# A change to a kernel

A Trainium2 kernel in Tile for eight cores. Each change is traced through the code before it is run; then its result is given, and at the end why.

## The inputs

From the reference program:

~~~python
D_MODEL = 2048
BATCH = 1
SEQ = 256
DEPTH = 1
HEAD_DIM = 128
A_HEADS = 12
DILATED_PATTERNS = ((128, 1), (512, 4), (2048, 16))
B_HEADS = 8
M_HEADS = 4
M_HEAD_DIM = 256
MEM_LEN = 256
A_WIDTH = A_HEADS * HEAD_DIM
B_WIDTH = B_HEADS * HEAD_DIM
M_WIDTH = M_HEADS * M_HEAD_DIM
N_BRANCH = 3
BLK = 128
REL_BUCKETS = 32
REL_MAX_DIST = 2048
EPS = 1e-6
IN_WIDTHS = (A_WIDTH, A_WIDTH, A_WIDTH, A_WIDTH,
             B_WIDTH, B_WIDTH, B_WIDTH, B_WIDTH, B_HEADS,
             M_WIDTH, M_WIDTH, N_BRANCH * D_MODEL)
IN_COLS = 4 * A_WIDTH + 4 * B_WIDTH + B_HEADS + 2 * M_WIDTH + N_BRANCH * D_MODEL
kernel_name = "hybrid_gated_dilated_fox_memory_block"
_drawn_inputs = setup_float32
def setup_float32(seed: int = 0) -> dict:
    key = jax.random.key(0)
    ks = jax.random.split(key, 20)
    f32 = jnp.float32
    def gain(k, shape):
        return 1.0 + 0.02 * jax.random.normal(k, shape, f32)
    return {
        "x": jax.random.normal(ks[0], (BATCH, SEQ, D_MODEL), f32),
        "mem": jax.random.normal(ks[1], (BATCH, MEM_LEN, D_MODEL), f32),
        "norm_g": gain(ks[2], (DEPTH, D_MODEL)),
        "mem_norm_g": gain(ks[3], (DEPTH, D_MODEL)),
        "w_in": jax.random.normal(ks[4], (DEPTH, D_MODEL, IN_COLS), f32) * D_MODEL ** -0.5,
        "b_forget": jnp.linspace(2.0, 6.0, B_HEADS, dtype=f32)[None]
                    + 0.1 * jax.random.normal(ks[5], (DEPTH, B_HEADS), f32),
        "b_gate": 0.02 * jax.random.normal(ks[6], (DEPTH, N_BRANCH, D_MODEL), f32),
        "rel_bias": 0.1 * jax.random.normal(ks[7], (REL_BUCKETS, A_HEADS), f32),
        "q_norm_a": gain(ks[8], (DEPTH, HEAD_DIM)),
        "k_norm_a": gain(ks[9], (DEPTH, HEAD_DIM)),
        "q_norm_b": gain(ks[10], (DEPTH, HEAD_DIM)),
        "k_norm_b": gain(ks[11], (DEPTH, HEAD_DIM)),
        "q_norm_m": gain(ks[12], (DEPTH, M_HEAD_DIM)),
        "k_norm_m": gain(ks[13], (DEPTH, M_HEAD_DIM)),
        "w_mem_kv": jax.random.normal(ks[14], (DEPTH, D_MODEL, 2 * M_WIDTH), f32) * D_MODEL ** -0.5,
        "w_proj_a": jax.random.normal(ks[15], (DEPTH, A_WIDTH, D_MODEL), f32) * A_WIDTH ** -0.5,
        "w_proj_b": jax.random.normal(ks[16], (DEPTH, B_WIDTH, D_MODEL), f32) * B_WIDTH ** -0.5,
        "w_proj_m": jax.random.normal(ks[17], (DEPTH, M_WIDTH, D_MODEL), f32) * M_WIDTH ** -0.5,
        "w_out": jax.random.normal(ks[18], (DEPTH, D_MODEL, D_MODEL), f32) * D_MODEL ** -0.5,
    }
def setup_float32(seed=0):
    import zlib
    import numpy as np
    out = dict(_drawn_inputs(seed))
    spreads = {}
    factors = {'norm_g': 8.0,
     'mem_norm_g': 8.0,
     'b_gate': 8.0,
     'rel_bias': 8.0,
     'q_norm_a': 8.0,
     'k_norm_a': 8.0,
     'q_norm_b': 8.0,
     'k_norm_b': 8.0,
     'q_norm_m': 8.0,
     'k_norm_m': 8.0}
    for name, (base, spread) in spreads.items():
        noise = np.random.default_rng([zlib.crc32(name.encode()), seed]).standard_normal(out[name].shape)
        drawn = base * np.exp(spread * noise) if base else spread * noise
        out[name] = __import__('jax').numpy.asarray(drawn.astype(out[name].dtype))
    for name, factor in factors.items():
        out[name] = (out[name] * factor).astype(out[name].dtype)
    return out
def setup_inputs():
    return {k: jnp.asarray(v).astype(jnp.bfloat16) for k, v in setup_float32(0).items()}
~~~

## The kernel

This version passes the check below.

~~~python
import math
import numpy as np
import ml_dtypes
from concourse import bass, mybir
from concourse.replica_groups import get_cc_xor_peer_info
BF = mybir.dt.bfloat16
HF = mybir.dt.float16
F32 = mybir.dt.float32
ALU = mybir.AluOpType
ACTF = mybir.ActivationFunctionType
AX = mybir.AxisListType
GROUPS = [list(range(8))]
NEG = -1.0e30
EPS = 1e-6
KT = 16
def input_shard_spec():
    return {}
def _bias_basis():
    d = 255 - np.arange(512)
    dc = np.maximum(d, 1).astype(np.float32)
    large = 16 + (np.log(dc / np.float32(16)) / np.float32(math.log(128)) * 16).astype(np.int32)
    bucket = np.where(d < 16, np.maximum(d, 0), np.minimum(large, 31))
    m = ((d >= 0) & (d <= 128)).astype(int) + ((d >= 0) & (d % 4 == 0)) + ((d >= 0) & (d % 16 == 0))
    out = np.zeros((34, 512), np.float32)
    for y in range(512):
        if m[y] > 0:
            out[bucket[y], y] = 1.0
    ln = np.where(m > 0, np.log(np.maximum(m, 1)), NEG).astype(np.float32)
    hi = ln.astype(ml_dtypes.bfloat16).astype(np.float32)
    out[32] = hi
    out[33] = np.where(m > 0, ln - hi, 0.0)
    return out.astype(ml_dtypes.bfloat16)
def kernel(tc, ins, outs):
    nc = tc.nc
    out = outs[0][0]
    x, mem = ins["x"][0], ins["mem"][0]
    w_in, w_kv = ins["w_in"][0], ins["w_mem_kv"][0]
    pid = nc.partition_id()
    r = pid % 2
    p = pid // 2
    def inline(name, arr):
        return nc.inline_tensor(arr.view(np.uint8), name=name).bitcast(BF)
    j = np.arange(128)[:, None]
    k = np.arange(128)[None, :]
    ident_d = inline("c_ident", np.eye(128, dtype=np.float32).astype(ml_dtypes.bfloat16))
    flip_d = inline("c_flip", np.eye(128, dtype=np.float32)[::-1].astype(ml_dtypes.bfloat16))
    tri = np.stack([j <= k, np.where(k <= j, 0.0, NEG)], axis=1).astype(np.float32)
    tri_d = inline("c_tri", tri.reshape(128, 256).astype(ml_dtypes.bfloat16))
    oh_d = inline("c_oh", _bias_basis())
    scr_f = nc.dram_tensor("scr_f", [3, 768], BF)
    from contextlib import ExitStack
    PE, ACT, DVE, POOL, SP = (
        mybir.EngineType.PE,
        mybir.EngineType.Activation,
        mybir.EngineType.DVE,
        mybir.EngineType.Pool,
        mybir.EngineType.SP,
    )
    with ExitStack() as es:
        pool = es.enter_context(tc.sbuf_pool(name="sbuf", bufs=1))
        acc = es.enter_context(tc.psum_pool(name="acc", bufs=4))
        tpp = es.enter_context(tc.psum_pool(name="tpp", bufs=2))
        att = es.enter_context(tc.psum_pool(name="att", bufs=2))
        es.enter_context(tc.manual_schedule(engines={PE, ACT, DVE, POOL, SP}))
        gp = nc.gpsimd
        def new_acc():
            return acc.tile([128, 512], F32, name="acc", tag="acc")
        def new_tp(dt):
            return tpp.tile([128, 1024], dt, name="tp", tag="tp")
        def new_att():
            return att.tile([128, 512], F32, name="att", tag="att")
        wv = w_in.rearrange("(kt p) c -> p kt c", p=128)
        kvv = w_kv.rearrange("(kt p) c -> p kt c", p=128)
        xv = x.rearrange("(t p) c -> p t c", p=128)
        memv = mem.rearrange("(t p) c -> p t c", p=128)
        xs = pool.tile([128, 2, 2048], BF, name="xs")
        ms = pool.tile([128, 2, 2048], BF, name="ms")
        tri = pool.tile([128, 5, 128], BF, name="tri")
        flip = pool.tile([128, 128], BF, name="flip")
        xres = pool.tile([128, 2, 256], BF, name="xres")
        RING = 14
        PACE = 3
        FREE = 12
        SLOT = 2304
        chunks = []
        loaded = {}
        def ring(nk, n, parts):
            chunks.append((nk, n, parts))
        def plain(f):
            chunks.append(f)
        def load_x(c):
            paced(nc.sync.dma_start(out=xs[:, :, c * 512 : (c + 1) * 512], in_=xv[:, :, c * 512 : (c + 1) * 512]))
        plain(lambda: load_x(0))
        offBF, offBS = r * 3072 + p * 256 + 6144, r * 1024 + p * 256 + 7168
        for c in range(4):
            if c < 3:
                plain(lambda c=c: load_x(c + 1))
            k0 = c * 4
            ring(
                4,
                512,
                [
                    (0, 256, lambda k0=k0: wv[:, k0 : k0 + 4, bass.ds(offBF, 256)]),
                    (256, 256, lambda k0=k0: wv[:, k0 : k0 + 4, bass.ds(offBS, 256)]),
                ],
            )
        offM = r * 1024 + p * 256 + 10240
        for h in range(2):
            ring(8, 264, [(0, 264, lambda h=h: wv[:, h * 8 : h * 8 + 8, bass.ds(offM, 264)])])
        def load_mem(h):
            paced(
                nc.sync.dma_start(
                    out=ms[:, :, h * 512 : h * 512 + 512], in_=memv[:, :, h * 512 : h * 512 + 512]
                )
            )
        plain(
            lambda: paced(
                nc.sync.dma_start(out=tri[:, 0:4:3, :], in_=tri_d[:, :].rearrange("p (a c) -> p a c", a=2))
            )
        )
        for h in range(4):
            plain(lambda h=h: load_mem(h))
        AK = ((0, 6), (6, 11), (11, 16))
        for off in (r * 4608 + p * 384, r * 1536 + p * 384 + 1536):
            for k0, k1 in AK:
                ring(k1 - k0, 384, [(0, 384, lambda k0=k0, k1=k1, off=off: wv[:, k0:k1, bass.ds(off, 384)])])
        for h in range(2):
            ring(8, 256, [(0, 256, lambda h=h: kvv[:, h * 8 : h * 8 + 8, bass.ds(r * 1024 + p * 256, 256)])])
        plain(lambda: paced(nc.sync.dma_start(out=flip[:], in_=flip_d[:, :])))
        for u in range(2):
            plain(
                lambda u=u: paced(
                    nc.sync.dma_start(
                        out=xres[:, :, u * 128 : u * 128 + 128], in_=xv[:, :, bass.ds(pid * 128 + u * 1024, 128)]
                    )
                )
            )
        GORD = (1, 0, 2)
        for b in GORD:
            for h in range(2):
                ring(
                    8,
                    256,
                    [(0, 256, lambda h=h, b=b: wv[:, h * 8 : h * 8 + 8, bass.ds(pid * 256 + (12296 + b * 2048), 256)])],
                )
        def wcols(name, k0, k1):
            return lambda: ins[name][0].rearrange("(kt p) c -> p kt c", p=128)[:, k0:k1, bass.ds(pid * 256, 256)]
        ring(8, 256, [(0, 256, wcols("w_proj_b", 0, 8))])
        ring(6, 256, [(0, 256, wcols("w_proj_a", 0, 6))])
        ring(6, 256, [(0, 256, wcols("w_proj_a", 6, 12))])
        ring(8, 256, [(0, 256, wcols("w_proj_m", 0, 8))])
        wo = ins["w_out"][0].rearrange("(kt p) c -> p kt c", p=128)
        for h in range(2):
            if h == 1:
                hold = len(chunks)
            ring(
                8,
                256,
                [
                    (u * 128, 128, lambda h=h, u=u: wo[:, h * 8 : h * 8 + 8, bass.ds(pid * 128 + u * 1024, 128)])
                    for u in range(2)
                ],
            )
        st = dict(next=0, issued=0, used=0, hold=hold)
        flight = []
        def paced(inst):
            if len(flight) >= FREE + PACE:
                tc.add_manual_dep(
                    inst.ins,
                    flight[-PACE].ins.name,
                    mybir.DependencyInfo(mybir.DependencyClass.Sync, mybir.DependencyReason.DATA),
                    reason="pace the weight stream",
                )
            if st.get("after"):
                tc.add_manual_dep(
                    inst.ins,
                    st["after"].ins.name,
                    mybir.DependencyInfo(mybir.DependencyClass.Sync, mybir.DependencyReason.DATA),
                    reason="the broadcast goes first",
                )
            flight.append(inst)
        def want():
            st["used"] += 1
            prefetch()
            return loaded[st["used"] - 1]
        def prefetch():
            while st["next"] < len(chunks) and st["next"] < st.get("hold", 10**6) and (st["issued"] < max(st["used"], 1) - 1 + RING or callable(chunks[st["next"]])):
                ch = chunks[st["next"]]
                st["next"] += 1
                if callable(ch):
                    ch()
                    continue
                nk, n, parts = ch
                tile = pool.tile([128, SLOT], BF, name="W", tag="W", bufs=RING)
                v = tile[:, 0 : nk * n].rearrange("p (k n) -> p k n", k=nk)
                cuts = (0, nk) if len(parts) > 1 else (0, nk // 2, nk)
                for o, w, f in parts:
                    for k0, k1 in zip(cuts, cuts[1:]):
                        paced(nc.sync.dma_start(out=v[:, k0:k1, o : o + w], in_=f()[:, k0:k1, :]))
                loaded[st["issued"]] = v
                st["issued"] += 1
        ident = pool.tile([128, 128], BF, name="ident")
        nc.scalar.dma_start(out=ident[:], in_=ident_d[:, :])
        sm = pool.tile([46, 128], BF, name="sm")
        nc.scalar.dma_start(out=sm[0:16, :], in_=ins["norm_g"][0].rearrange("(a b) -> a b", b=128))
        nc.scalar.preload_act_table_set("natural_log_exp_and_others")
        tab = pool.tile([34, 12], BF, name="tab")
        gp.memset(tab[:], 1.0)
        gp.dma_start(out=tab[0:32, :], in_=ins["rel_bias"][:, :])
        oh = pool.tile([34, 384], BF, name="oh")
        gp.dma_start(out=oh[:], in_=oh_d[:, bass.ds(128 - r * 128, 384)])
        bfb = pool.tile([128, 8], BF, name="bfb")
        gp.dma_start(out=bfb[:], in_=ins["b_forget"][0].partition_broadcast(128))
        gp.dma_start(out=sm[32:33, :], in_=ins["q_norm_a"][:, :])
        gp.dma_start(out=sm[33:34, :], in_=ins["k_norm_a"][:, :])
        gp.dma_start(out=sm[34:35, :], in_=ins["q_norm_b"][:, :])
        gp.dma_start(out=sm[35:36, :], in_=ins["k_norm_b"][:, :])
        gp.dma_start(out=sm[36:38, :], in_=ins["q_norm_m"][0].rearrange("(a b) -> a b", b=128))
        gp.dma_start(out=sm[38:40, :], in_=ins["k_norm_m"][0].rearrange("(a b) -> a b", b=128))
        gp.dma_start(out=sm[16:32, :], in_=ins["mem_norm_g"][0].rearrange("(a b) -> a b", b=128))
        for b in range(3):
            gp.dma_start(
                out=sm[40 + 2 * b : 42 + 2 * b, :],
                in_=ins["b_gate"][0, b, bass.ds(pid * 256, 256)].rearrange("(j c) -> j c", c=128),
            )
        eF = pool.tile([128, 2, 2, 8, 128], BF, name="eF")
        gp.memset(eF[:, :, :, 1:, :], 0.0)
        for blk, val in ((1, 1.0), (2, 0.0), (4, NEG)):
            gp.memset(tri[:, blk, :], val)
        SC = 32.0
        eps_x = pool.tile([128, 1], F32, name="eps_x")
        nc.vector.memset(eps_x[:], EPS / SC / SC)
        eps_h = pool.tile([128, 1], F32, name="eps_h")
        nc.vector.memset(eps_h[:], EPS)
        ones = pool.tile([128, 128], F32, name="ones")
        nc.vector.memset(ones[:], 1.0)
        warm = pool.tile([128, 512], BF, name="warm")
        nc.vector.memset(warm[:], 0.0)
        def rsqrt(name, ss, n, mul, eps):
            y = pool.tile([128, n], F32, name=f"rq_{name}")
            nc.scalar.activation(y[:], ss, ACTF.Ln, scale=mul, bias=eps[:])
            nc.scalar.activation(y[:], y[:], ACTF.Exp, scale=-0.5)
            return y
        wps = new_att()
        for _ in range(5):
            nc.tensor.matmul(wps[:], warm[:, 0:128], warm[:], start=True, stop=True)
        cols = pool.tile([128, 46], F32, name="cols")
        pst = new_tp(BF)
        nc.tensor.transpose(pst[:, 0:16], sm[0:16, :], ident[0:16, 0:16])
        nc.vector.tensor_scalar(cols[:, 0:16], pst[:, 0:16], 1.0 / SC, None, ALU.mult)
        identh = pool.tile([128, 128], HF, name="identh")
        nc.vector.tensor_copy(identh[:], ident[:])
        junk = pool.tile([128, 2048], BF, name="junk")
        xT = pool.tile([128, KT, 256], HF, name="xT")
        mT = pool.tile([128, KT, 256], HF, name="mT")
        def transposed(src, dst, gcol, c, h):
            ps = new_tp(BF)
            v = ps[:, 0:512].rearrange("p (k t) -> p k t", k=2)
            kt0 = c * 4 + 2 * h
            for kk in range(2):
                for t in range(2):
                    nc.tensor.transpose(
                        v[:, kk, t * 128 : t * 128 + 128],
                        src[:, t, (kt0 + kk) * 128 : (kt0 + kk) * 128 + 128],
                        ident[:],
                    )
            g = cols[:, gcol + kt0 : gcol + kt0 + 2].unsqueeze(2).to_broadcast([128, 2, 256])
            nc.vector.tensor_tensor(dst[:, kt0 : kt0 + 2, :], v, g, ALU.mult)
        G = {
            "a": pool.tile([128, 7, 384], HF, name="G_a"),
            "b": pool.tile([128, 7, 256], HF, name="G_b"),
            "m": pool.tile([128, 7, 256], HF, name="G_m"),
        }
        slotF = [0, 6]
        slotS = [1, 2]
        def evac(eng, dst, src, rs):
            if eng == "v":
                nc.vector.tensor_scalar(dst, src, rs, None, ALU.mult)
            else:
                nc.scalar.activation(dst, src, ACTF.Copy, scale=rs)
        def slot(nm, s):
            return G[nm][:, s, :]
        def exchange(nm):
            g = G[nm]
            with tc.collective(
                replica_groups=GROUPS, shared_outs=[g[:, 3:6, :]], sems=1, alternate_barrier_sems=True
            ) as cc:
                (recv,) = cc.sems
                for arm in tc.SwitchCoreId([mybir.EngineType.Pool], n=128):
                    peer = get_cc_xor_peer_info(arm.logical, 1, node_id_4=arm.node_id_4)
                    rr = arm.logical % 2
                    m = peer.peer_dma_mask
                    kw = dict(remote_sem=recv, pid=peer.peer_pid, routing_id=peer.peer_routing_id, dma_engine_mask=m)
                    cc.remote_dma(g[:, 3, :], g[:, 6 - 6 * rr, :], **kw)
                    cc.remote_dma(g[:, 4:6, :], g[:, 1:3, :], **kw)
                    cc.wait_inc(recv, 2 * m.bit_count(), acquire=[g[:, 3:6, :]])
        def broadcast(dst, src):
            with tc.collective(replica_groups=GROUPS, shared_outs=[dst], sems=1) as cc:
                inc = cc.remote_dma_broadcast_einops(dst, src, remote_sem=cc.sems[0], repeat="R p f -> S p R f")
                cc.wait_inc(cc.sems[0], inc, acquire=[dst])
        frow = pool.tile([3, 2, 384], BF, name="frow")
        T_A = pool.tile([128, 6, 256], BF, name="T_A")
        def bias_a():
            psf = new_att()
            tabm = pool.tile([34, 3], BF, name="tabm")
            nc.vector.tensor_copy(tabm[:], tab[:, bass.ds(p * 3, 3)])
            nc.tensor.matmul(psf[0:3, 0:384], tabm[:], oh[:], start=True, stop=True)
            nc.vector.tensor_copy(frow[:, 0, :], psf[0:3, 0:384])
            nc.vector.tensor_tensor(frow[:, 1, :], psf[0:3, 0:384], frow[:, 0, :], ALU.subtract)
        aB = [new_acc() for _ in range(2)]
        ssx = pool.tile([128, 2, 4], F32, name="ssx")
        def x_chunk(c):
            for h in range(2):
                transposed(xs, xT, 0, c, h)
            for t in range(2):
                nc.scalar.activation(
                    junk[:, 0:512], xs[:, t, c * 512 : c * 512 + 512], ACTF.Square, accum_out=ssx[:, t, c : c + 1]
                )
        def b_chunk(c):
            W = want()
            for kk in range(4):
                kt = c * 4 + kk
                for t in range(2):
                    nc.tensor.matmul(
                        aB[t][:], xT[:, kt, t * 128 : t * 128 + 128], W[:, kk, :], start=kt == 0, stop=kt == KT - 1
                    )
        prefetch()
        x_chunk(0)
        for c in range(1, 4):
            x_chunk(c)
            b_chunk(c - 1)
            if c == 3:
                bias_a()
        ssx2 = pool.tile([128, 2], F32, name="ssx2")
        nc.vector.tensor_reduce(ssx2[:], ssx[:], AX.X, ALU.add)
        rs_x = rsqrt("x", ssx2[:], 2, 1.0 / 2048 / SC / SC, eps_x)
        b_chunk(3)
        for t in range(2):
            evac("v", slot("b", slotF[t]), aB[t][:, 0:256], rs_x[:, t : t + 1])
            evac("s", slot("b", slotS[t]), aB[t][:, 256:512], rs_x[:, t : t + 1])
        exchange("b")
        gp.dma_start(out=scr_f[:, :], in_=frow[:].rearrange("h a y -> h (a y)"))
        def small_vectors():
            pst = new_tp(BF)
            nc.tensor.transpose(pst[:, 0:46], sm[:, :], ident[0:46, 0:46])
            nc.vector.tensor_scalar(cols[:, 16:32], pst[:, 16:32], 1.0 / SC, None, ALU.mult)
            nc.vector.tensor_copy(cols[:, 32:46], pst[:, 32:46])
            for i, (a, b, s) in enumerate(((32, 33, 128), (34, 35, 128), (36, 38, 256), (37, 39, 256))):
                nc.vector.scalar_tensor_tensor(
                    gqk[:, i : i + 1], cols[:, a : a + 1], 1.0 / math.sqrt(s), cols[:, b : b + 1], ALU.mult, ALU.mult
                )
            nc.vector.tensor_scalar(bgh[:], cols[:, 40:46], 0.5, None, ALU.mult)
        gqk = pool.tile([128, 4], F32, name="gqk")
        bgh = pool.tile([128, 6], F32, name="bgh")
        rbc = pool.tile([128, 256], F32, name="rbc")
        diag = pool.tile([128, 2, 128], F32, name="diag")
        def diag_of_rstd():
            for t in range(2):
                nc.vector.tensor_scalar(diag[:, t, :], ident[:], rs_x[:, t : t + 1], None, ALU.mult)
        def row_of_rstd():
            ps = new_att()
            for t in range(2):
                nc.tensor.matmul(ps[:, t * 128 : t * 128 + 128], ones[:], diag[:, t, :], start=True, stop=True)
            nc.vector.tensor_copy(rbc[:], ps[:, 0:256])
        lfe = pool.tile([128, 8, 32], BF, name="lfe")
        T_B = pool.tile([128, 2, 256], F32, name="T_B")
        def bias_b():
            lfm = pool.tile([128, 2, 2, 2], BF, name="lfm")
            lfe0 = lfe[:, 0, :].rearrange("p (a t h) -> p a t h", a=2, t=2)
            nc.vector.tensor_copy(lfm[:], lfe0[:, :, :, bass.ds(p * 2, 2)])
            mk = tri[:].rearrange("p b c -> p (b c)")[:, bass.ds(384 - r * 128, 256)]
            psc = new_att()
            for i in range(2):
                n = 0
                for t in range(2):
                    for a in range(2):
                        nc.tensor.matmul(
                            psc[:, i * 256 + t * 128 : i * 256 + 256],
                            lfm[:, a, t, i : i + 1].to_broadcast([128, 128]),
                            tri[:, 0 : 2 - t, :],
                            start=n == 0,
                            stop=n == 3,
                        )
                        n += 1
            nc.vector.tensor_tensor(
                T_B[:],
                mk.unsqueeze(1).to_broadcast([128, 2, 256]),
                psc[:].rearrange("p (h k) -> p h k", h=2),
                ALU.subtract,
            )
        everyO = {
            "a": pool.tile([128, 8, 3, 128], BF, name="eO_a"),
            "b": pool.tile([128, 8, 2, 128], BF, name="eO_b"),
            "m": pool.tile([128, 8, 2, 128], BF, name="eO_m"),
        }
        sent = {}
        coll = {}
        def send(dst, src, i):
            return coll["cc"].remote_dma_broadcast_einops(
                dst, src, remote_sem=coll["cc"].sems[i], repeat="R p f -> S p R f"
            )
        def attention(nm):
            g = G[nm]
            nch = 3 if nm == "a" else 2
            n = nch * 128
            nh = 1 if nm == "m" else nch
            dh = n // nh
            dk = dh // 128
            sq = pool.tile([128, 3 * n], HF, name="sq", tag="sq")
            gf = g[:, bass.ds(r * 3, 3), :].rearrange("p s n -> p (s n)")
            gz = g[:, bass.ds(r * 3 + 3, 1), :].squeeze(1)
            sqs = 1.0 / 64
            nc.scalar.activation(sq[:], gf, ACTF.Square, scale=sqs)
            yield
            ss = pool.tile([128, 3 * nh], F32, name=f"ssh_{nm}")
            nc.vector.tensor_reduce(ss[:], sq[:].rearrange("p (g d) -> p g d", d=dh), AX.X, ALU.add)
            rs = rsqrt(nm, ss[:], 3 * nh, 1.0 / dh / sqs / sqs, eps_h)
            yield
            kn = pool.tile([128, 3, n], HF, name=f"kn_{nm}")
            nc.vector.tensor_tensor(
                kn[:].rearrange("p s (h d) -> p (s h) d", d=dh),
                gf.rearrange("p (g d) -> p g d", d=dh),
                rs[:].unsqueeze(2).to_broadcast([128, 3 * nh, dh]),
                ALU.mult,
            )
            yield
            gi = {"a": 0, "b": 1, "m": 2}[nm]
            qT = pool.tile([128, nch, 128], HF, name=f"qT_{nm}")
            kT = pool.tile([128, nch, 256], HF, name=f"kT_{nm}")
            ps = new_tp(HF)
            for c in range(nch):
                nc.tensor.transpose(ps[:, c * 128 : c * 128 + 128], kn[:, 0, c * 128 : c * 128 + 128], identh[:])
            if nm == "m":
                for c in range(2):
                    nc.vector.tensor_scalar(
                        qT[:, c, :], ps[:, c * 128 : c * 128 + 128], gqk[:, gi + c : gi + c + 1], None, ALU.mult
                    )
            else:
                nc.vector.tensor_scalar(
                    qT[:].rearrange("p c q -> p (c q)"), ps[:, 0:n], gqk[:, gi : gi + 1], None, ALU.mult
                )
            ps = new_tp(HF)
            for c in range(nch):
                for t in range(2):
                    nc.tensor.transpose(
                        ps[:, c * 256 + t * 128 : c * 256 + t * 128 + 128],
                        kn[:, 1 + t, c * 128 : c * 128 + 128],
                        identh[:],
                    )
            nc.scalar.copy(kT[:].rearrange("p c q -> p (c q)"), ps[:, 0 : 2 * n])
            yield
            th = pool.tile([128, n], F32, name="th", tag="th", bufs=2)
            nc.vector.tensor_scalar(th[:], gz, -80.0, None, ALU.max)
            nc.scalar.activation(th[:], th[:], ACTF.Exp, scale=-1.0)
            nc.scalar.activation(th[:], th[:], ACTF.Ln, bias=1.0)
            nc.scalar.activation(th[:], th[:], ACTF.Exp, scale=-1.0)
            yield
            P = pool.tile([128, nh * 256], HF, name=f"P_{nm}")
            den = pool.tile([128, nh], F32, name=f"den_{nm}")
            mx = pool.tile([128, nh], F32, name=f"mx_{nm}")
            srcs = []
            for h0 in range(0, nh, 2):
                hs = list(range(h0, min(h0 + 2, nh)))
                m = len(hs)
                S = new_att()
                for i, h in enumerate(hs):
                    if nm == "a":
                        for a in range(2):
                            nc.tensor.matmul(
                                S[:, i * 256 : i * 256 + 256], flip[:], T_A[:, 2 * h + a, :], start=a == 0, stop=False
                            )
                    for c in range(dk):
                        nc.tensor.matmul(
                            S[:, i * 256 : i * 256 + 256],
                            qT[:, h * dk + c, :],
                            kT[:, h * dk + c, :],
                            start=c == 0 and nm != "a",
                            stop=c == dk - 1,
                        )
                Sv = S[:, 0 : m * 256].rearrange("p (h k) -> p h k", h=m)
                src = S
                if nm == "b":
                    src = pool.tile([128, 512], F32, name="sb")
                    sv = src[:].rearrange("p (h k) -> p h k", h=2)
                    nc.vector.tensor_tensor(sv, Sv, T_B[:], ALU.add)
                    Sv = sv
                nc.vector.tensor_reduce(mx[:, h0 : h0 + m], Sv, AX.X, ALU.max, negate=True)
                srcs.append((hs, src))
            yield
            for hs, src in srcs:
                for i, h in enumerate(hs):
                    nc.scalar.activation(
                        P[:, h * 256 : h * 256 + 256],
                        src[:, i * 256 : i * 256 + 256],
                        ACTF.Exp,
                        bias=mx[:, h : h + 1],
                        accum_out=den[:, h : h + 1],
                    )
            yield
            rd = pool.tile([128, nh], F32, name=f"rd_{nm}")
            nc.vector.reciprocal(rd[:], den[:])
            ps = new_tp(HF)
            for i in range(2 * nh):
                nc.tensor.transpose(ps[:, i * 128 : i * 128 + 128], P[:, i * 128 : i * 128 + 128], identh[:])
            PT = pool.tile([128, nh * 256], HF, name=f"PT_{nm}")
            if nh == 1:
                nc.vector.tensor_copy(PT[:], ps[:, 0:256])
            else:
                nc.vector.tensor_copy(PT[:, 0:256], ps[:, 0:256])
                nc.scalar.copy(PT[:, 256 : nh * 256], ps[:, 256 : nh * 256])
            yield
            sz = pool.tile([128, n], F32, name=f"sz_{nm}")
            nc.vector.tensor_tensor(sz[:], th[:], gz, ALU.mult)
            O = new_att()
            for h in range(nh):
                for t in range(2):
                    nc.tensor.matmul(
                        O[:, h * dh : h * dh + dh],
                        PT[:, h * 256 + t * 128 : h * 256 + t * 128 + 128],
                        g[:, bass.ds(4 + t - r * 3, 1), h * dh : h * dh + dh].squeeze(1),
                        start=t == 0,
                        stop=t == 1,
                    )
            og = pool.tile([128, n], BF, name=f"og_{nm}")
            for h in range(nh):
                sl = slice(h * dh, h * dh + dh)
                nc.vector.scalar_tensor_tensor(og[:, sl], O[:, sl], rd[:, h : h + 1], sz[:, sl], ALU.mult, ALU.mult)
            yield
            ps = new_tp(BF)
            for c in range(nch):
                nc.tensor.transpose(ps[:, c * 128 : c * 128 + 128], og[:, c * 128 : c * 128 + 128], ident[:])
            oT = pool.tile([128, n], BF, name=f"oT_{nm}")
            done = nc.vector.tensor_copy(oT[:], ps[:, 0:n])
            if nm == "m":
                st["hold"], st["after"] = 10**6, done
                prefetch()
            dst = everyO[nm][:].rearrange("p r c q -> p r (c q)")
            if nm == "b":
                broadcast(dst, oT[:])
            else:
                sent[nm] = send(dst, oT[:], "am".index(nm))
            yield
        def proj_a(s):
            aA = [new_acc() for _ in range(2)]
            for k0, k1 in AK:
                W = want()
                for kt in range(k0, k1):
                    for t in range(2):
                        nc.tensor.matmul(
                            aA[t][:, 0:384],
                            xT[:, kt, t * 128 : t * 128 + 128],
                            W[:, kt - k0, :],
                            start=kt == 0,
                            stop=kt == KT - 1,
                        )
                    if kt % 2 and kt != KT - 1:
                        yield
            for t in range(2):
                evac("vs"[t], slot("a", (slotF, slotS)[s][t]), aA[t][:, 0:384], rs_x[:, t : t + 1])
            yield
        ssm = pool.tile([128, 2], F32, name="ssm")
        mem_rs = []
        def mem_stats(t):
            nc.scalar.activation(junk[:], ms[:, t, :], ACTF.Square, accum_out=ssm[:, t : t + 1])
            if t == 1:
                mem_rs.append(rsqrt("mem", ssm[:], 2, 1.0 / 2048 / SC / SC, eps_x))
        def proj_kv():
            aK = [new_acc() for _ in range(2)]
            for h in range(2):
                W = want()
                for kk in range(8):
                    kt = h * 8 + kk
                    for t in range(2):
                        nc.tensor.matmul(
                            aK[t][:, 0:256],
                            mT[:, kt, t * 128 : t * 128 + 128],
                            W[:, kk, :],
                            start=kt == 0,
                            stop=kt == KT - 1,
                        )
                    if kk == 3:
                        yield
                if h == 0:
                    yield
            for t in range(2):
                evac("s", slot("m", slotS[t]), aK[t][:, 0:256], mem_rs[0][:, t : t + 1])
            exchange("m")
            yield
        gth = pool.tile([128, 3, 2, 256], BF, name="gth")
        gss = {}
        def gates():
            for b in GORD:
                pg = new_acc()
                for h in range(2):
                    W = want()
                    for q in range(2):
                        for kk in range(q * 4, q * 4 + 4):
                            kt = h * 8 + kk
                            for jj in range(2):
                                nc.tensor.matmul(
                                    pg[:, jj * 256 : jj * 256 + 256],
                                    W[:, kk, jj * 128 : jj * 128 + 128],
                                    xT[:, kt, :],
                                    start=kt == 0 and jj == 0,
                                    stop=kt == KT - 1 and jj == 1,
                                )
                        if not (h == 1 and q == 1):
                            yield
                gs = pool.tile([128, 2, 256], F32, name=f"gs{b}")
                gss[b] = gs
                nc.vector.tensor_tensor(
                    gs[:],
                    pg[:].rearrange("p (j t) -> p j t", j=2),
                    rbc[:].unsqueeze(1).to_broadcast([128, 2, 256]),
                    ALU.mult,
                )
                yield
        def gate_tanh(b):
            for jj in range(2):
                nc.scalar.activation(
                    gth[:, b, jj, :], gss[b][:, jj, :], ACTF.Tanh, scale=0.5, bias=bgh[:, 2 * b + jj : 2 * b + jj + 1]
                )
        aM = [new_acc() for _ in range(2)]
        for h in range(2):
            W = want()
            for kk in range(8):
                kt = h * 8 + kk
                for t in range(2):
                    nc.tensor.matmul(
                        aM[t][:, 0:264],
                        xT[:, kt, t * 128 : t * 128 + 128],
                        W[:, kk, :],
                        start=kt == 0,
                        stop=kt == KT - 1,
                    )
            if h == 0:
                small_vectors()
                for c in range(2):
                    transposed(ms, mT, 16, 0, c)
        at = {nm: attention(nm) for nm in "bam"}
        next(at["b"])
        next(at["b"])
        ff = pool.tile([128, 2, 8], F32, name="ff")
        for t in range(2):
            nc.vector.scalar_tensor_tensor(
                ff[:, t, :], aM[t][:, 0:8], rs_x[:, t : t + 1], bfb[:], ALU.mult, ALU.add
            )
        fa = pool.tile([128, 2, 8], F32, name="fa")
        nc.vector.scalar_tensor_tensor(fa[:], ff[:], -1.0, ff[:], ALU.mult, ALU.max)
        nc.scalar.activation(fa[:], fa[:], ACTF.Exp, scale=-1.0)
        nc.scalar.activation(fa[:], fa[:], ACTF.Ln, bias=1.0)
        for t in range(2):
            evac("s", slot("m", slotF[t]), aM[t][:, 8:264], rs_x[:, t : t + 1])
        ls = pool.tile([128, 2, 8], F32, name="ls")
        nc.vector.scalar_tensor_tensor(ls[:], ff[:], 0.0, fa[:], ALU.min, ALU.subtract)
        lfb = pool.tile([128, 2, 2, 8], BF, name="lfb")
        nc.vector.tensor_copy(lfb[:, 0], ls[:])
        nc.vector.tensor_tensor(lfb[:, 1], ls[:], lfb[:, 0], ALU.subtract)
        broadcast(lfe[:], lfb[:].rearrange("p a t h -> p (a t h)"))
        gp.dma_start(out=T_A[:], in_=bass.AP(scr_f, 0, [[1, 128], [384, 6], [1, 256]]))
        def step(g):
            next(g, None)
        fa0, fa1 = proj_a(0), proj_a(1)
        def mem_chunk(c):
            transposed(ms, mT, 16, c // 2, c % 2)
        kv = proj_kv()
        gt = gates()
        def play(score):
            for o in score.split():
                if o in "bam":
                    step(at[o])
                elif o[0] == "M":
                    mem_chunk(int(o[1]))
                elif o[0] == "S":
                    mem_stats(int(o[1]))
                elif o[0] == "t":
                    gate_tanh(int(o[1]))
                else:
                    {"0": lambda: step(fa0), "1": lambda: step(fa1), "k": lambda: step(kv), "g": lambda: step(gt),
                     "B": bias_b, "R": row_of_rstd, "r": diag_of_rstd, "X": lambda: exchange("a")}[o]()
        play("b 0 0 0 b M2 b 0 0 B 0 b b M3 0 M4 0 1 b M5 1 b M6 1 b M7 S0 1 r 1 S1 R 1 1 1 X")
        play("k k a k k a g a g g m a a g m a m a g g a m m g m a m g g")
        with tc.collective(
            replica_groups=GROUPS, shared_outs=[everyO["a"][:], everyO["m"][:]], sems=2
        ) as coll["cc"]:
            play("a m g m g m g")
            for i, nm in enumerate("am"):
                coll["cc"].wait_inc(coll["cc"].sems[i], sent[nm], acquire=[everyO[nm][:]])
        W_p = {"b": [want()], "a": [want(), want()], "m": [want()]}
        W_o = [want(), want()]
        eM0 = pool.tile([128, 8, 256], BF, name="eM0")
        eM1 = [pool.tile([128, 8, 128], BF, name=f"eM1{jj}") for jj in range(2)]
        mgT = pool.tile([128, 2, 2, 128], BF, name="mgT")
        pus = {}
        def project(nm, t, jj):
            nch = 3 if nm == "a" else 2
            if (nm, 0) not in pus:
                pus[nm, 0] = new_acc()
            pu = pus[nm, 0]
            o = (t * 2 + jj) * 128
            for k in range(4 * nch):
                w = W_p[nm][k // 6] if nm == "a" else W_p[nm][0]
                nc.tensor.matmul(
                    pu[:, o : o + 128],
                    w[:, k % 6 if nm == "a" else k, jj * 128 : jj * 128 + 128],
                    everyO[nm][:, 2 * (k // nch) + t, k % nch, :],
                    start=k == 0,
                    stop=k == 4 * nch - 1,
                )
        part = {}
        def gated(nm, t, j0, j1):
            d = pool.tile([128, j1 - j0, 128], F32, name=f"mp_{nm}{t}{j0}")
            nc.vector.scalar_tensor_tensor(
                d[:],
                gth[:, "abm".index(nm), j0:j1, t * 128 : t * 128 + 128],
                1.0,
                pus[nm, 0][:, t * 256 + j0 * 128 : t * 256 + j1 * 128].rearrange("p (j q) -> p j q", q=128),
                ALU.add,
                ALU.mult,
            )
            return d
        def gate_b(t):
            part[t] = gated("b", t, 0, 2)
        def gate_a(t):
            d = gated("a", t, 0, 2)
            nc.vector.tensor_tensor(part[t][:], part[t][:], d[:], ALU.add)
        def merge(t, j0, j1):
            d = gated("m", t, j0, j1)
            nc.vector.tensor_tensor(mgT[:, t, j0:j1], part[t][:, j0:j1], d[:], ALU.add)
        play("t1 t0 t2")
        for g in (gt, at["a"], at["m"]):
            for _ in g:
                pass
        dsts = [eM0[:], eM1[0][:], eM1[1][:]]
        with tc.collective(replica_groups=GROUPS, shared_outs=dsts, sems=3) as cc:
            incs = []
            for nm, gate in (("b", gate_b), ("a", gate_a)):
                for t in range(2):
                    for jj in range(2):
                        project(nm, t, jj)
                    gate(t)
            for i, (t, j0, j1) in enumerate(((0, 0, 2), (1, 0, 1), (1, 1, 2))):
                for jj in range(j0, j1):
                    project("m", t, jj)
                merge(t, j0, j1)
                incs.append(
                    cc.remote_dma_broadcast_einops(
                        dsts[i],
                        mgT[:, t, j0:j1].rearrange("p j q -> p (j q)"),
                        remote_sem=cc.sems[i],
                        repeat="R p f -> S p R f",
                    )
                )
            for i in range(3):
                cc.wait_inc(cc.sems[i], incs[i], acquire=[dsts[i]])
        def out_proj(po, t, n0, n1):
            ks = [(c, jj) for jj in range(2) for c in range(8)]
            for i, (c, jj) in enumerate(ks):
                lhs = eM0[:, c, jj * 128 : jj * 128 + 128] if t == 0 else eM1[jj][:, c, :]
                k = c * 2 + jj
                nc.tensor.matmul(
                    po[:, n0:n1], lhs, W_o[k // 8][:, k % 8, n0:n1], start=i == 0, stop=i == KT - 1
                )
        PIECES = ((0, 0, 2), (1, 0, 1), (1, 1, 2))
        fin = pool.tile([128, 2, 256], BF, name="fin")
        with tc.collective(
            replica_groups=GROUPS, shared_outs=[eF[:, :, :, 1:, :]], sems=3, alternate_barrier_sems=True
        ) as cc:
            for t, u0, u1 in PIECES:
                po = new_att()
                sl = slice(u0 * 128, u1 * 128)
                out_proj(po, t, u0 * 128, u1 * 128)
                nc.vector.scalar_tensor_tensor(fin[:, t, sl], po[:, sl], 0.5, xres[:, t, sl], ALU.mult, ALU.add)
                nc.vector.tensor_copy(
                    eF[:, t, u0:u1, 0, :], fin[:, t, sl].rearrange("p (u c) -> p u c", c=128)
                )
            for arm in tc.SwitchCoreId([mybir.EngineType.Pool], n=128):
                rr = arm.logical % 8
                if rr:
                    peer = get_cc_xor_peer_info(arm.logical, rr, node_id_4=arm.node_id_4)
                    for i, (t, u0, u1) in enumerate(PIECES):
                        for u in range(u0, u1):
                            cc.remote_dma(
                                eF[:, t, u, rr, :],
                                fin[:, t, u * 128 : u * 128 + 128],
                                remote_sem=cc.sems[i],
                                pid=peer.peer_pid,
                                routing_id=peer.peer_routing_id,
                                dma_engine_mask=peer.peer_dma_mask,
                            )
                else:
                    cc.wait_entry_barrier(synchronizes=[])
                    n = sum(
                        get_cc_xor_peer_info(arm.logical + q, q, node_id_4=arm.node_id_4).peer_dma_mask.bit_count()
                        for q in range(1, 8)
                    )
                    for i, (t, u0, u1) in enumerate(PIECES):
                        cc.wait_inc(cc.sems[i], n * (u1 - u0), acquire=[eF[:, t, u0:u1, 1:, :]])
        for t, u0, u1 in PIECES:
            nc.sync.dma_start(
                out=out[t * 128 : t * 128 + 128, u0 * 1024 : u1 * 1024],
                in_=eF[:, t, u0:u1].rearrange("p u r c -> p (u r c)"),
            )
~~~

## The check

Each version is built for the chip and then run in the instruction-level simulator with its race detector on. The run must end, and the outputs must be finite and agree with the reference within bounds. A version can fail by a data race, a semaphore race, a deadlock, NaN or inf, wrong values, a read of memory that it has not written, or a refusal by the build. The simulator fills memory that was never written with NaN and refuses most reads of bytes that still belong to an earlier tile. Tile gives a tile its slot at its first write; tiles of one tag take their slots in the order in which the code first writes them, while other ready work may be reordered; a deadlock over slots is found when the kernel is built. The race detector takes semaphore waits and drains, with what follows from them, as order. Queue order serves between TensorE's matmuls and transposes, except in the row-tile case below; on another engine it does not order a compute instruction's write after an earlier compute instruction's read, whatever the distance. It also counts as data races, when nothing orders them, two engines on one PSUM bank and 32-partition quadrant, reads included; two matmuls from different row tiles of one tiling mode into one bank and quadrant; and two Pool instructions in which different Q7 cores both read or both write the same 16 partitions, the cores being counted from each operand's start partition. A wait on an engine's compute instruction covers its earlier compute instructions. Most reads of SBUF or PSUM bytes last written under another tensor's name are refused, padding included.

## Change 1, to the kernel above

~~~diff
--- before.py
+++ after.py
@@ -66,7 +66,7 @@
         def new_acc():
             return acc.tile([128, 512], F32, name="acc", tag="acc")
         def new_tp(dt):
-            return tpp.tile([128, 1024], dt, name="tp", tag="tp")
+            return tpp.tile([128, 512 if dt == F32 else 1024], dt, name="tp", tag="tp")
         def new_att():
             return att.tile([128, 512], F32, name="att", tag="att")
         wv = w_in.rearrange("(kt p) c -> p kt c", p=128)
@@ -691,13 +691,8 @@
         eM0 = pool.tile([128, 8, 256], BF, name="eM0")
         eM1 = [pool.tile([128, 8, 128], BF, name=f"eM1{jj}") for jj in range(2)]
         mgT = pool.tile([128, 2, 2, 128], BF, name="mgT")
-        pus = {}
-        def project(nm, t, jj):
+        def project(nm, t, jj, pu, o):
             nch = 3 if nm == "a" else 2
-            if (nm, 0) not in pus:
-                pus[nm, 0] = new_acc()
-            pu = pus[nm, 0]
-            o = (t * 2 + jj) * 128
             for k in range(4 * nch):
                 w = W_p[nm][k // 6] if nm == "a" else W_p[nm][0]
                 nc.tensor.matmul(
@@ -707,26 +702,43 @@
                     start=k == 0,
                     stop=k == 4 * nch - 1,
                 )
-        part = {}
-        def gated(nm, t, j0, j1):
+        part = pool.tile([128, 2, 2, 128], F32, name="part")
+        def gated(nm, t, j0, j1, pu):
             d = pool.tile([128, j1 - j0, 128], F32, name=f"mp_{nm}{t}{j0}")
             nc.vector.scalar_tensor_tensor(
                 d[:],
                 gth[:, "abm".index(nm), j0:j1, t * 128 : t * 128 + 128],
                 1.0,
-                pus[nm, 0][:, t * 256 + j0 * 128 : t * 256 + j1 * 128].rearrange("p (j q) -> p j q", q=128),
+                pu[:, 0 : (j1 - j0) * 128].rearrange("p (j q) -> p j q", q=128),
                 ALU.add,
                 ALU.mult,
             )
             return d
-        def gate_b(t):
-            part[t] = gated("b", t, 0, 2)
-        def gate_a(t):
-            d = gated("a", t, 0, 2)
-            nc.vector.tensor_tensor(part[t][:], part[t][:], d[:], ALU.add)
-        def merge(t, j0, j1):
-            d = gated("m", t, j0, j1)
-            nc.vector.tensor_tensor(mgT[:, t, j0:j1], part[t][:, j0:j1], d[:], ALU.add)
+        def branch_b():
+            pu = new_acc()
+            for t in range(2):
+                for jj in range(2):
+                    project("b", t, jj, pu, (jj * 2 + t) * 128)
+            nc.vector.scalar_tensor_tensor(
+                part[:].rearrange("p t j q -> p j t q"),
+                gth[:, 1].rearrange("p j (t q) -> p j t q", t=2),
+                1.0,
+                pu[:].rearrange("p (j t q) -> p j t q", j=2, t=2),
+                ALU.add,
+                ALU.mult,
+            )
+        def branch_a(t):
+            pu = new_acc()
+            for jj in range(2):
+                project("a", t, jj, pu, jj * 128)
+            d = gated("a", t, 0, 2, pu)
+            nc.vector.tensor_tensor(part[:, t], part[:, t], d[:], ALU.add)
+        def branch_m(t, j0, j1):
+            pu = new_acc() if t == 0 else new_tp(F32)
+            for jj in range(j0, j1):
+                project("m", t, jj, pu, (jj - j0) * 128)
+            d = gated("m", t, j0, j1, pu)
+            nc.vector.tensor_tensor(mgT[:, t, j0:j1], part[:, t, j0:j1], d[:], ALU.add)
         play("t1 t0 t2")
         for g in (gt, at["a"], at["m"]):
             for _ in g:
@@ -734,15 +746,11 @@
         dsts = [eM0[:], eM1[0][:], eM1[1][:]]
         with tc.collective(replica_groups=GROUPS, shared_outs=dsts, sems=3) as cc:
             incs = []
-            for nm, gate in (("b", gate_b), ("a", gate_a)):
-                for t in range(2):
-                    for jj in range(2):
-                        project(nm, t, jj)
-                    gate(t)
+            branch_b()
             for i, (t, j0, j1) in enumerate(((0, 0, 2), (1, 0, 1), (1, 1, 2))):
-                for jj in range(j0, j1):
-                    project("m", t, jj)
-                merge(t, j0, j1)
+                if j0 == 0:
+                    branch_a(t)
+                branch_m(t, j0, j1)
                 incs.append(
                     cc.remote_dma_broadcast_einops(
                         dsts[i],
~~~

### Trace

1. The diff, hunk by hunk.
 - `new_tp`: for F32 the tile is [128, 512], otherwise [128, 1024]; tag "tp", two PSUM slots.
 - `project` takes `pu` and `o`; the dictionary `pus` goes.
 - `part` becomes one F32 SBUF tile [128, 2, 2, 128]; `gated` takes `pu` and reads from column 0.
 - `branch_b`, `branch_a`, `branch_m` replace `gate_b`, `gate_a`, `merge`; accumulators come from tags "acc" (4 slots) and "tp" (2 slots).
 - The collective body now runs b, then a(0), m(0,0,2), a(1), m(1,0,1), m(1,1,2).

2. `new_tp` sizes. A bf16 or fp16 tile [128, 1024] is 2048 bytes per partition, one bank. F32 at 512 columns is also 2048 bytes. The tag's slot therefore stays one bank, and the total stays 4 + 2 + 2 = 8 banks. Existing callers pass BF or HF and keep 1024. This closes on the arithmetic.

3. Slots of "acc". Does the rotation deadlock? Earlier takers are aB (2), aM (2), proj_a(0) (2), proj_a(1) (2), proj_kv (2) and gates (3). All of these are last read by an evac or by the gate multiply with `rbc`, traced before this region. The new takers are branch_b, branch_a(0), branch_m(0) and branch_a(1): four tiles. Each is read last by its own `scalar_tensor_tensor`, which depends only on its own matmuls, on `gth` and on slots already released. The order of first writes equals the code order. Nothing later takes "acc", since `out_proj` uses `new_att`. No cycle appears.

4. Slots of "tp". `branch_m(1, 0, 1)` and `branch_m(1, 1, 2)` each take one. The earlier users include the transposes of attention, which in "a" and "m" each end with `ps = new_tp(BF)`, read by `nc.vector.tensor_copy(oT[:], ps[:, 0:n])`. Those copies precede in the vector queue and in PE order. Two pieces take the two slots. No later tp tile exists. Does a read of bytes under another tensor's name occur? Each piece reads only `pu[:, 0 : (j1 - j0) * 128]`, that is columns 0 to 127, which `project("m", 1, jj, pu, (jj - j0) * 128)` writes at offset 0 for jj = 0 and also for jj = 1 with j0 = 1. The read is covered.

5. Accumulation groups in one bank. In branch_b, four groups run at offsets `(jj * 2 + t) * 128`: (t0,j0) 0, (t0,j1) 256, (t1,j0) 128, (t1,j1) 384. Each runs its 8 matmuls to completion before the next starts. The Trainium skill's PSUM page says that `first_mm` clears bits over the bank and not data, so a finished group keeps its sum. Groups are sequential, never open together. The same holds for branch_a (12 matmuls at 0, then 12 at 128) and branch_m(0). Each width is 128, ending at most at column 512.

6. Does the engine read a bank while PE writes it? In the old code one `pus[nm, 0]` bank held both t halves, so t=1 matmuls had to wait for gate(0). Now each tile has one reader after all of its matmuls, and different tiles lie in different banks. The reader needs the last matmul through Tile's tracking, and slot reuse waits for the release. `manual_schedule` fixes engine order; the matmuls precede their reader in the code. All PE operands here span 128 partitions, so there is one row tile. This closes on distinct banks.

7. branch_b's views. Output `part[:].rearrange("p t j q -> p j t q")`: iterates j, t, q with strides 128, 256, 1. Input `gth[:, 1].rearrange("p j (t q) -> p j t q", t=2)`: strides 256, 128, 1. `pu` is split as (j t q) at j*256 + t*128. So part[t, j, q] = (gth[1, j, t*128+q] + 1) * pu[(j*2+t)*128+q], matching the written offsets. Index 1 is "b" in "abm". Is a four-dimensional operand legal? Partition plus three free dims is p, j, t, q. The pu and gth views collapse to one run of 512, while part cannot. The DVE scalar-operands page describes a layout of three 3-D patterns for two-tensor instructions; whether the partition counts in that figure it does not say. Existing code supplies a comparison: the `lfm` copy has a view of p, a, t, h, and `kn`'s multiply with a broadcast has p, g, d. No earlier `scalar_tensor_tensor` has three free dims.

8. That question continues. The SBUF page describes an operand as a start address with step/num pairs in a 4-D tensor layout, with the partition carried by a channel count rather than a pair. Under that reading three free dims fit a 3-D pattern exactly. No printed line refuses this one, and only one input is a PSUM tensor, which keeps the rule of at most one. `gth` is BF16 in SBUF and `part` F32 in SBUF, both at partition 0. A small doubt remains.

9. `part` as one tile. branch_b writes all 512 elements before any read. `branch_a(t)` reads and writes `part[:, t]`, in place, elementwise at equal addresses, shapes [128, 2, 128] against d's [128, 2, 128]. `branch_m(0)` reads `part[:, 0, 0:2]`; branch_a(1) then touches `part[:, 1]`, disjoint. branch_m(1, 0, 1) reads `part[:, 1, 0:1]`, and the last `part[:, 1, 1:2]`. All are vector instructions whose dependences Tile tracks. Tile names `mp_a00`, `mp_a10`, `mp_m00`, `mp_m10`, `mp_m11` are distinct with their own tags. SBUF changes: `mp_b00` and `mp_b10` (1024 bytes each) go, and `part` (2048) arrives. Net growth is zero.

10. gth readiness and weights. `play("t1 t0 t2")` precedes. `W_p` tiles come from `want()` above, unchanged in order; the a weights are now last read by branch_a(1), after the first m project. Does any ring slot need them earlier? After the held last w_out chunk, no further chunk is issued; `hold` was lifted in attention "m" before. With RING = 14, the final chunks need only slots of long-consumed tiles. No wait turns on the new order.

11. Collective. `incs` still receives three entries in order, with `dsts[i]` and `mgT[:, t, j0:j1]` unchanged. Each `remote_dma` follows the merge that writes its source. Semaphores 0, 1 and 2 and their waits are as before. The move of branch_a(1) after the first send only delays sends 1 and 2; every core runs the same order, so no cross-core cycle arises.

12. Weighing. No fault is met on the traced lines. The riskiest new access is branch_b's three-free-dim vector instruction, whose offsets `(jj * 2 + t) * 128` match its `(j t q)` view and whose dimension count fits a 3-D pattern. Next comes the tp slots' reuse as F32, closed by the 2048-byte size and by reading only the 128 written columns. The forecast is a pass, with a small residue for a builder refusal.

Verdict before the run: it passes the check (chance of passing: 88 in 100).

### Result

The version was refused by the build.

~~~text
AssertionError: scalar_tensor_tensor: out lowers to [[512, 128], [128, 2], [256, 2], [1, 128]], which has 3 free dimensions of more than one element; the compiler back end takes at most two besides the partition dimension (contiguous dimensions merge: slice or rearrange the operand so that they do, or issue one scalar_tensor_tensor per outer index) (the compiler back end: "ScalarTensorTensor instruction requires 2D or 3D inputs")
~~~

## Trying a fix

The message names the out operand of the scalar_tensor_tensor in branch_b. The change stores `part` as p, t, j, q with steps 256, 128, 1, and its view `"p t j q -> p j t q"` swaps the middle two. Hence [128, 2], [256, 2], [1, 128] after the partition pair [512, 128]: 128·2 is not 256's predecessor in order, so nothing merges and three free dimensions remain where two are allowed. Step 7 saw that this operand cannot collapse, but step 8 let three pass. A repair must give out at most two. Storing `part` as p, j, t, q, the order of `pu` and `gth`, keeps the single instruction; its later uses must then index t second. Two instructions, one per t, would also do, but lose the merged gate. The remaining scalar_tensor_tensor operands have at most two.

~~~diff
--- before.py
+++ after.py
@@ -721,8 +721,8 @@
                     project("b", t, jj, pu, (jj * 2 + t) * 128)
             nc.vector.scalar_tensor_tensor(
-                part[:].rearrange("p t j q -> p j t q"),
-                gth[:, 1].rearrange("p j (t q) -> p j t q", t=2),
+                part[:].rearrange("p j t q -> p j (t q)"),
+                gth[:, 1],
                 1.0,
-                pu[:].rearrange("p (j t q) -> p j t q", j=2, t=2),
+                pu[:].rearrange("p (j c) -> p j c", j=2),
                 ALU.add,
                 ALU.mult,
@@ -733,5 +733,5 @@
                 project("a", t, jj, pu, jj * 128)
             d = gated("a", t, 0, 2, pu)
-            nc.vector.tensor_tensor(part[:, t], part[:, t], d[:], ALU.add)
+            nc.vector.tensor_tensor(part[:, :, t], part[:, :, t], d[:], ALU.add)
         def branch_m(t, j0, j1):
             pu = new_acc() if t == 0 else new_tp(F32)
@@ -739,5 +739,5 @@
                 project("m", t, jj, pu, (jj - j0) * 128)
             d = gated("m", t, j0, j1, pu)
-            nc.vector.tensor_tensor(mgT[:, t, j0:j1], part[:, t, j0:j1], d[:], ALU.add)
+            nc.vector.tensor_tensor(mgT[:, t, j0:j1], part[:, j0:j1, t], d[:], ALU.add)
         play("t1 t0 t2")
         for g in (gt, at["a"], at["m"]):
~~~

All three tensor operands of branch_b become [128, 2, 256] and lower to one run of 512 elements. `part[:, :, t]` has two free dimensions, step 256 and step 1, and matches `d` at [128, 2, 128]; the merges match likewise. `part` keeps its size, and the PSUM slots and sends stay as traced. The two t halves now interleave in `part`, but only VectorE touches them and Tile tracks the uses. A fault hidden by the build refusal is the main residue. Chance of passing: 92 in 100.

The patched version passed the check.

The run confirms that the build accepts the regrouped operands and that the outputs pass; the patched version was not run on a chip. It cures the fault and keeps the single gate instruction and the branch order. "128·2 is not 256's predecessor in order" is no merge test: j over t would need a step of 512 and has 128; t over q would need 128 and has 256. No further place needs mending.

## Why change 1 failed

The rule is the compiler back end's, given in the refusal: a `scalar_tensor_tensor` operand may keep at most two free dimensions of more than one element, counted after contiguous ones merge. An outer dimension with a nonzero step merges when its step equals the inner step times the inner count. Before the change, `gated` worked on one t at a time, so `gth` kept j and q, and the output `d` and the `pu` slice were contiguous runs.

On a chip. The build refuses this version, so no program exists and nothing reaches a chip.

The trace in hindsight. Step 8 went wrong, and step 12 repeats it in "whose dimension count fits a 3-D pattern". Step 7 had found the right place and wrote that `part` "cannot" collapse. Step 8 then took the partition to lie outside the 3-D pattern, on the strength of a general 4-D layout, and closed on "No printed line refuses this one". An absent refusal is no permission.

The printed code gave step 8 no precedent: every passing `scalar_tensor_tensor`, such as those on `fa` and `ls` or in `gated`, has two free dimensions or fewer.

Step 7 offers the `lfm` copy and `kn`'s multiply as comparisons, but each operand there has at most two free dimensions after merging. In the copy's input, a steps 16 and t steps 8 with count 2, so they merge. Step 11 says that moving `branch_a(1)` delays sends 1 and 2, but the same work precedes them in both versions; only send 0 comes earlier. Step 9's net growth of zero holds, and the patched version keeps it.

To carry over. When a `scalar_tensor_tensor` gets a permuted or sliced view, write out the step and count of each free dimension, drop those of one element, merge those where a nonzero outer step equals inner step times count, and require at most two left.
